# A change to a kernel

A Trainium2 kernel in raw Bass. Each change is traced through the code before it is run; then its result is given, and at the end why.

## The inputs

From the reference program:

~~~python
D_MODEL = 2048
BATCH = 1
SEQ = 256
DEPTH = 1
MOBA_HEADS = 8
MOBA_HEAD_DIM = 128
MOBA_WIDTH = MOBA_HEADS * MOBA_HEAD_DIM
MOBA_BLOCK = 256
MOBA_TOPK = 3
MOBA_Q_CHUNK = 64
PARTIAL_ROPE_DIM = MOBA_HEAD_DIM // 4
MLA_HEADS = 8
MLA_NOPE_DIM = 128
MLA_ROPE_DIM = 64
MLA_V_DIM = 128
MLA_Q_RANK = 512
MLA_KV_RANK = 256
MLA_WIDTH = MLA_HEADS * MLA_V_DIM
MLA_Q_BLOCK = 128
ROPE_THETA = 500000.0
D_FF = -(-8 * D_MODEL // (3 * 256)) * 256
EPS = 1e-6
N_BRANCHES = 2
IN_SIZES = (MOBA_WIDTH, MOBA_WIDTH, MOBA_WIDTH, MLA_Q_RANK, MLA_KV_RANK, MLA_ROPE_DIM, N_BRANCHES * D_MODEL)
IN_COLS = sum(IN_SIZES)
GLA_HEADS = 4
GLA_DK = 128
GLA_DV = 256
GLA_RANK = 16
GLA_TAU = 16.0
GLA_CHUNK = 64
DIFF_HEADS = 4
DIFF_DQK = 128
DIFF_DV = 2 * DIFF_DQK
Q_BLOCK = 128
D_FF_2 = 5632
CONV_W = 3
GLA_QK = GLA_HEADS * GLA_DK
GLA_V = GLA_HEADS * GLA_DV
DIFF_QK = DIFF_HEADS * 2 * DIFF_DQK
DIFF_V = DIFF_HEADS * DIFF_DV
MIX_WIDTH = GLA_V + DIFF_V
IN_COLS_2 = sum(IN_SPLITS)
def setup_inputs(seed=0):
    out = dict(first_inputs(seed))
    for name, value in second_inputs(seed + 1).items():
        if name != "x":
            out[name + "_2"] = value
    return out
def setup_inputs(seed=0):
    import zlib
    import numpy as np
    out = dict(_drawn_inputs(seed))
    spreads = {}
    factors = {'attn_norm': 5.311,
     'q_norm': 8.0,
     'kv_norm': 8.0,
     'b_alpha_2': 2.754,
     'lambda_q1_2': 8.0,
     'conv_b_2': 4.983,
     'ffn_norm': 8.0}
    for name, (base, spread) in spreads.items():
        noise = np.random.default_rng([zlib.crc32(name.encode()), seed]).standard_normal(out[name].shape)
        drawn = base * np.exp(spread * noise) if base else spread * noise
        out[name] = __import__('jax').numpy.asarray(drawn.astype(out[name].dtype))
    for name, factor in factors.items():
        out[name] = (out[name] * factor).astype(out[name].dtype)
    return out
~~~

## The kernel

This version passes the check below. Parts that the changes do not touch are left out, as marked.

~~~python
from contextlib import ExitStack
import numpy as np
import concourse.bass as bass
from concourse import mybir
F32 = mybir.dt.float32
F32R = mybir.dt.float32r
I32 = mybir.dt.int32
U16 = mybir.dt.uint16
ALU = mybir.AluOpType
ACT = mybir.ActivationFunctionType
AX = mybir.AxisListType
ds = bass.ds
P = 128
TT = 2
T = P * TT
W = 512
CK = 2
# ... lines 18 to 23 left out
KD = D // P
DT = D // W
DFF = 5632
KF = DFF // P
FT = DFF // W
# ... lines 29 to 43 left out
C2 = dict(gq=0, gk=512, gv=1024, gg=2048, ga=3072, dq=3088, dk=4112, dv=5136)
# ... lines 45 to 55 left out
LAMBDA_INIT = 0.2
A0, E0, H0, B0, R0, M0 = 0, 8192, 22528, 26624, 34816, 47104
END = 53200
# ... lines 59 to 65 stand in the diff
E_AGAIN = (7, 11)
E_FORMS = tuple(sorted(D_S2[:4] + E_AGAIN))
# ... lines 68 to 74 stand in the diff
    def __init__(self, no, run, stage, i, nk, forms, c0, g0, t0):
        self.no, self.run, self.stage, self.i, self.nk, self.forms = no, run, stage, i, nk, forms
        self.c0, self.g0, self.t0, self.par = c0, g0, t0, t0 % 2
        self.wide = stage in ("out", "ffn", "ffn2")
    def chunk(self, k, h):
        return self.c0 + 2 * k + h
    def set(self, k):
        return self.g0 + self.forms.index(k)
def places(runs):
    slots, prev, turn = [], [], []
    for order, (n, skips) in zip(PLACES, runs):
        at, start = 0, len(slots)
        for c in range(start, start + n):
            at += c in skips
            slot = order[at % 6]
            before = [b for b in range(start, c) if slots[b] == slot]
            prev.append(before[-1] if before else None)
# ... lines 92 to 137 left out
def two_blocks(nc, a, out):
    ctx = ExitStack()
    with ctx:
# ... lines 141 to 145 left out
        def at(name, word, shape, dt=F32):
            return nc.alloc_sbuf_tensor_at(name, [P] + shape, dt, offset=base + 4 * word)
        xa = [at("xa_hi", A0, [KD, T], F32R), at("xa_lo", A0 + 4096, [KD, T], F32R)]
        xb = [at("xb_hi", B0, [KD, T], F32R), at("xb_lo", B0 + 4096, [KD, T], F32R)]
# ... lines 150 to 155 left out
        xf = at("xf", f0, [3, 2, 4, P], F32R)
        xf_raw = at("xf_raw", f0, [3, 2, 4, P])
        xo = at("xo", M0 + 2048, [1, 2, 4, P], F32R)
        xo_raw = at("xo_raw", M0 + 2048, [1, 2, 4, P])
# ... lines 160 to 280 left out
        f_hi, f_lo, f_used = sem("f_hi"), sem("f_lo"), sem("f_used")
        t1_ok, t2_ok, t3_ok, t4_ok = sem("t1_ok"), sem("t2_ok"), sem("t3_ok"), sem("t4_ok")
        t_hi, t_lo, t_used = sem("t_hi"), sem("t_lo"), sem("t_used")
        xf_sum, xf_hi, xf_lo = sem("xf_sum"), sem("xf_hi"), sem("xf_lo")
# ... lines 285 to 369 left out
        order = [
            ("qkv", 6, KD, 0), ("gate0", 4, KD, 0), ("cq", 1, KD, 1), ("ckv", 1, KD, 1),
            ("uq", 3, 4, 0), ("ukv", 4, 2, 0),
            ("gate1", 4, KD, 0), ("branch", 8, 8, 4), ("out", 0, KD, 4), ("ffn", 0, KD, FT),
            ("down", 0, KF, 4), ("in2a", 2, KD, 0), ("ga", 1, CK, 0), ("in2b", NB, KD, 4),
            ("o2", 4, KD, 0), ("ffn2", 2 * F_FIRST, KD, FT), ("down2", 0, KF, 0)]
        n_chunk = n_tile = 0
        n_item = 0
        for name, tiles, k, items in order:
            PH[name] = (n_chunk, n_tile, n_item, k // CK)
            n_chunk += tiles * k // CK + (name == "ffn2")
            n_tile += tiles if name != "ga" else 0
            n_item += items
        SQ = dict(x=2, c=3, h=7, f=11, x2=13, m0=17, m1=18, x3=20, g0=23, g1=24)
# ... lines 384 to 390 left out
        for run, stages_of in enumerate((("out", "ffn", "down"), ("ffn2", "down2"))):
            tile0 = PH[stages_of[0]][1]
# ... lines 393 to 403 stand in the diff
        run_b, run_c = runs
        n_ffn = FT - F_FIRST
# ... lines 406 to 408 left out
        ffn_b = run_b[3:-2]
        d0, d1, e0, e1 = run_b[-2], run_b[-1], run_c[-2], run_c[-1]
        ends = [r[-1].chunk(r[-1].nk - 1, 1) + 1 for r in runs]
# ... lines 412 to 415 left out
        F_OLD2 = PH["ffn2"][0] + 2 * F_FIRST * KD // CK
        def last_in(slot, run=0):
            return max(c for c in range(ends[run]) if f_slot[c] == slot) + 1
        def old_use(p, c):
            start = (F_OLD, F_OLD2)[p.run]
            return max(n for n in range(start - RING, start) if n % RING // 2 == f_slot[c] % 2) + 1
        def evictions(run, par):
# ... lines 423 to 432 stand in the diff
            if p.wide:
                return tf[:, p.set(k) % 2], tf_raw[:, p.set(k) % 2]
# ... lines 435 to 442 left out
        def turns(item):
            i2, i3 = PH["ffn"][2], PH["down"][2]
            return item + 1 - (FT if item >= i3 else 0)
# ... lines 446 to 448 left out
        def needs(c, t):
            if c < RING:
                return HALVES.index((t, c // 2)) + 1
            return HALVES.index((1, c // 2)) + 1
# ... lines 453 to 455 left out
        def _(sp):
# ... lines 457 to 507 left out
            def turn_plane(m, h, t):
                sp.wait_ge(planes_ok, 2 * m + h + 1)
                if m:
                    sp.wait_ge(ff_out, m)
# ... lines 512 to 521 stand in the diff
                sp.wait_ge(planes2_ok[j], 2 * m + 2)
                sp.dma_start(tplanes2[j][:, h, :, t * P:(t + 1) * P], planes2[j][:, h, t, :], transpose=True)\
                    .then_inc(planes2_turned[j], 16)
            def beside_chunk2(p, k, h):
# ... lines 526 to 532 stand in the diff
                    for h in range(2):
                        c = p.chunk(k, h)
                        slot = f_slot[c]
# ... lines 536 to 539 left out
                        w, col = {"out": (w_out, (2 * p.i + h) * W), "ffn": ((w_gate, w_up)[h], p.i * W), "down": (w_down, (2 * p.i + h) * W),
                                  "ffn2": (w_f2, h * DFF + p.i * W), "down2": (w_fo2, (2 * p.i + h) * W)}[p.stage]
                        sp.dma_start(wf_raw[:, slot, 1, :, :], w[:, CK * k:CK * k + CK, col:col + W])\
                            .then_inc(f_in[slot], 16)
                        (beside_chunk2 if p.run else beside_chunk)(p, k, h)
# ... lines 545 to 563 left out
            couple("ffn2", w_f2, w_f2, 0, DFF, KD, F_FIRST)
# ... lines 565 to 574 left out
        def _(pe):
# ... lines 576 to 646 left out
            def plain(phase, k, x, n_pairs, sides=None, item=None):
                n0, t0, _, per = PH[phase]
# ... lines 649 to 656 left out
            def couple(phase, k, xs, n_pairs, hooks, sides=None, k0=(0, 0)):
                n0, t0, _, per = PH[phase]
# ... lines 659 to 757 left out
            n0, t0, _, per = PH["qkv"]
# ... lines 759 to 771 left out
            for c in range(per):
                for t in range(TT):
                    if c == 0 and t == 0:
                        continue
                    for h in {(1, 0): (2,), (1, 1): (3,), (2, 0): (4,), (2, 1): (5,),
                              (3, 0): (6,), (3, 1): (7,)}.get((c, t), ()):
# ... lines 778 to 787 left out
            tile(Count(n0), per, KD, xa, tiles_of(t0 + 1), (t0 + 1) % 2)
            with pe.Fori(1, 3) as i:
                for j in range(2):
                    tile(Count(n0, i, 2 * per), j * per, KD, xa, tiles_of(t0 + j, i, 2), (t0 + j) % 2)
            n0, t0, _, per = PH["gate0"]
            for j in range(4):
                tile(Count(n0), j * per, KD, xa, tiles_of(t0 + j), (t0 + j) % 2,
                     beside=lambda c, j=j: moba_steps(j * per + c))
            n0, t0, i0, per = PH["cq"]
            tile(Count(n0), 0, KD, xa, tiles_of(t0), t0 % 2, beside=lambda c: moba_steps(4 * per + c))
            n0, t0, _, per = PH["ckv"]
            tile(Count(n0), 0, KD, xa, tiles_of(t0), t0 % 2, width=W_CKV,
                 hook={4: lambda: turn(i0, stg, 0)})
            n0, t0, _, per = PH["uq"]
# ... lines 802 to 807 left out
            n0, t0, _, per = PH["ukv"]
# ... lines 809 to 823 left out
            n0, t0, _, per = PH["gate1"]
            for j in range(4):
# ... lines 826 to 831 left out
                tile(Count(n0), j * per, KD, xa, tiles_of(t0 + j), (t0 + j) % 2, beside=beside)
            i0 = PH["branch"][2]
            n0, t0, _, per = PH["branch"]
            for i in pairs(pe, DT):
                n = Count(n0, i, 2 * per)
                if isinstance(i, int):
                    pe.wait_ge(y_done, MH)
                    tile(n, 0, 8, xb, tiles_of(t0), t0 % 2, beside=lambda c: mla_steps(4 * KD // CK + c))
                    pe.wait_ge(y_done, 2 * MH)
                else:
                    tile(n, 0, 8, xb, tiles_of(t0, i, 2), t0 % 2)
                tile(n, per, 8, xb, tiles_of(t0 + 1, i, 2), (t0 + 1) % 2, k0=8,
                     hook=None if isinstance(i, int) else {0: lambda: turn(i + (i0 - 1), stg, 0)})
            i1, i2 = PH["out"][2], PH["ffn"][2]
# ... lines 846 to 851 left out
            def touch(p, name, begun):
# ... lines 853 to 855 left out
                first = p is runs[p.run][0]
                if name in ("c11", "c21") and not {"c11", "c21"} & (begun - {name}):
                    if first:
                        pe.wait_ge(acc_free[p.par], evictions(p.run, p.par))
                    else:
                        pe.wait_ge(tile_sum, 4 * p.no - 2)
                if name in ("c12", "c22") and not {"c12", "c22"} & (begun - {name}):
                    if first:
                        pe.wait_ge(acc_free[1 - p.par], evictions(p.run, 1 - p.par))
                    else:
                        pe.wait_ge(tile_sum, 4 * p.no)
                turned_out = FT if p.run and not p.wide else 0
# ... lines 868 to 879 left out
                return True
            def operand(p, kb, t):
                x = xa if p.stage == "out" else xb if p.wide else [ff_hi, ff_lo]
# ... lines 883 to 889 stand in the diff
                return [operand(p, 2 * k, 1)] + [[ef[:, D_S.index(k), j, f, :] for j in range(2)] for f in range(3)]
            def strassen(p, k, begun):
                ca, cb, g = p.chunk(k, 0), p.chunk(k, 1), p.set(k)
                end = k == p.forms[-1]
                late = "c11" not in begun
                sa, sb = f_slot[ca], f_slot[cb]
                b11, b21 = ([wf[:, sa, j, kk, :] for j in range(2)] for kk in range(2))
                t3, b22 = ([wf[:, sb, j, kk, :] for j in range(2)] for kk in range(2))
                tt = t_set(p, k)[0]
                t1, t2, t4 = ([tt[:, j, f, :] for j in range(2)] for f in range(3))
                (c11, c21), (c12, c22) = results_of(p)
                form = forms(p, k)
                a11, a12, a22 = operand(p, 2 * k, 0), operand(p, 2 * k + 1, 0), operand(p, 2 * k + 1, 1)
                pe.wait_ge(f_lo, ca + 1)
                product(bank_p1, a11, *b11, touch(p, "p1", begun), end)
                if not late:
# ... lines 906 to 912 stand in the diff
                    pe.wait_ge(ef_lo, len(D_S) * p.run + D_RUNS[p.run].index(k) + 1)
                product(bank_q7, form[FD], *t3, touch(p, "q7", begun), end)
                if not late:
                    product(c12, form[FG], *b22, False, False).then_inc(f_used, 1)
                pe.wait_ge(t_lo, g + 1)
                product(bank_q5, form[FE], *t1, touch(p, "q5", begun), end)
                product(bank_q6, form[FF_], *t2, touch(p, "q6", begun), end)
                if late:
                    product(c11, a12, *b21, touch(p, "c11", begun), False).then_inc(f_used, 1)
                    product(c12, form[FG], *b22, touch(p, "c12", begun), False).then_inc(f_used, 1)
                product(c21, a22, *t4, touch(p, "c21", begun), False).then_inc(t_used, 1)
            def plain_pair(p, k, begun, between=None):
                end = k == p.nk - 1
# ... lines 926 to 942 left out
            for p in run_b:
                begun = set()
                for k in range(p.nk):
# ... lines 946 to 950 left out
                    if p is out1 and k == p.nk - 1:
# ... lines 952 to 958 left out
                    if p is d0 and k % 2 == 0:
                        pe.wait_ge(side, i2 + k // 2 + 1)
                    if p is d1 and k == p.nk - 1:
# ... lines 962 to 964 left out
                    if k in p.forms:
                        strassen(p, k, begun)
# ... lines 967 to 969 left out
            n0, t0, _, per = PH["in2a"]
            pe.wait_ge(tile_sum, 4 * len(run_b) - 2)
            tile(Count(n0), 0, KD, xb, tiles_of(t0), t0 % 2, sides=i3,
                 hook={2: lambda: turn(i3 + 2, strip(2), 0), 3: lambda: turn(i3 + 3, strip(3), 1)})
            pe.wait_ge(tile_sum, 4 * len(run_b))
            tile(Count(n0), per, KD, xb, tiles_of(t0 + 1), (t0 + 1) % 2)
            n1 = PH["ga"][0]
            pe.wait_ge(lo_ready, n1 + 1)
            for kb in range(KD):
                o = misf[1][0:GR, 0:T]
                wh, wl = (x[:, n1 % RING, kb, 0:GR] for x in (hi_ga, lo_ga))
                nc.tensor.matmul(o, wh, xb[0][:, kb, :], start=kb == 0, stop=False)
                nc.tensor.matmul(o, wl, xb[0][:, kb, :], start=False, stop=False)
                last = nc.tensor.matmul(o, wh, xb[1][:, kb, :], start=False, stop=kb == KD - 1)
# ... lines 984 to 989 left out
            n0, t0, _, per = PH["in2b"]
# ... lines 991 to 1068 left out
            n0, t0, _, per = PH["o2"]
# ... lines 1070 to 1092 left out
            n0, t0, _, per = PH["ffn2"]
# ... lines 1094 to 1127 left out
        def _(act):
# ... lines 1129 to 1171 left out
            n0, t0, _, per = PH["qkv"]
# ... lines 1173 to 1240 left out
            def head_out(n, s, head0=MH):
                nc.scalar.activation(xb[0][:, head0 + 2 * n + s, :], misf[s][:, 0:T], ACT.Copy).then_inc(y_hi, 1)
# ... lines 1243 to 1248 left out
            n0, t0, _, per = PH["gate0"]
# ... lines 1250 to 1298 left out
            n0, t0, _, per = PH["gate1"]
# ... lines 1300 to 1330 left out
            def x_form_hi(stage, q):
                act.wait_ge(xf_sum, forms_due(stage, q))
# ... lines 1333 to 1342 left out
            def f_hi_of(p, k, h):
                c = p.chunk(k, h)
                act.wait_ge(f_in[f_slot[c]], 16 * f_turn[c])
                if f_prev[c] is None:
                    act.wait_ge(chunk_used, old_use(p, c))
                if k in p.forms and h == 1:
                    act.wait_ge(t3_ok, p.set(k) + 1)
                nc.scalar.activation(wf[:, f_slot[c], 0, :, :], wf_raw[:, f_slot[c], 1, :, :], ACT.Copy)\
                    .then_inc(f_hi, 1)
            def t_hi_of(p, k):
                tt, tr = t_set(p, k)
                act.wait_ge(t4_ok, p.set(k) + 1)
                nc.scalar.activation(tt[:, 0, :, :], tr[:, 1, :, :], ACT.Copy).then_inc(t_hi, 1)
# ... lines 1356 to 1372 left out
            def ff_split_hi(m, run=0):
                act.wait_ge(ff_out, FT * run + m + 1)
                act.wait_ge(ef_sum, len(D_S) * run + sum(k // 2 <= m for k in D_RUNS[run]))
                nc.scalar.activation(ff_hi[:, 4 * m:4 * m + 4, :], ff_raw[:, 4 * m:4 * m + 4, :], ACT.Copy)\
                    .then_inc(hi_side, 1)
                for q, k in enumerate(D_RUNS[run]):
                    if k // 2 == m:
                        dst, src = (ef4, ef4_raw) if run else (ef, ef_raw)
                        nc.scalar.activation(dst[:, q, 0, :, :], src[:, q, 1, :, :], ACT.Copy).then_inc(ef_hi, 1)
            def p1_copy(p):
                act.wait_ge(t_used, p.set(p.forms[-1]) + 1)
                if p.stage == "ffn2":
                    act.wait_ge(staged, stages(PH["ffn2"][2] + p.i - 1))
                elif p is e0:
                    act.wait_ge(ff_out, 2 * FT)
                elif p is e1:
                    act.wait_ge(tile_sum, 4 * (e0.no + 1))
                elif p in ffn_b:
                    act.wait_ge(staged, stages(i2 + p.i - 1))
                elif p in (out1, f0):
                    act.wait_ge(staged, stages(i1 + 2 * p.no - 2))
                elif p is d1:
                    act.wait_ge(staged, stages(i3 + 1))
                nc.scalar.activation(sums_of(p)[0][:, 0, :], misf[0][:, 0:W], ACT.Copy).then_inc(p1_out, 1)
            def first_chunks(p):
                f_hi_of(p, 0, 0)
                f_hi_of(p, 0, 1)
                if 0 in p.forms:
                    t_hi_of(p, 0)
# ... lines 1402 to 1408 left out
            def x2_hi(j, pair):
                side_hi(i3 + j, xb, 4 * j, [gfin[:, 4 * j + q:4 * j + q + 1] for q in range(4)], pair=pair)
# ... lines 1411 to 1418 left out
            side_hi(i1 - 1, xa, 4 * (DT - 1))
# ... lines 1420 to 1422 left out
            t_hi_of(out0, 3)
# ... lines 1424 to 1428 left out
            t_hi_of(out0, 5)
            for k, h in ((6, 1), (7, 0), (7, 1)):
                f_hi_of(out0, k, h)
            p1_copy(out0)
# ... lines 1433 to 1435 left out
            t_hi_of(out1, 3)
# ... lines 1437 to 1441 left out
            t_hi_of(out1, 5)
# ... lines 1443 to 1445 left out
            p1_copy(out1)
# ... lines 1447 to 1457 left out
            x_form_hi("ffn", 0)
            h_squares(2)
            f_hi_of(f0, 4, 1)
            x_form_hi("ffn", 1)
# ... lines 1462 to 1467 left out
            x_form_hi("ffn", 2)
# ... lines 1469 to 1472 left out
            f_hi_of(f1, 2, 0)
            for p in ffn_b:
# ... lines 1475 to 1493 stand in the diff
                    ff_split_hi(1)
                first_chunks(after)
# ... lines 1496 to 1498 left out
            for p in (d0, d1):
                for k in range(2, p.nk):
# ... lines 1501 to 1503 left out
                    if p is d0 and k == 2:
                        gates_on(ffn_b[-1])
                    if p is d0 and k in (3, 5):
                        plane_copy(FT - 1, k // 4)
                    if p is d0 and k == 11:
                        ff_copy(FT - 1)
                    if p is d0 and k % 2 == 0 and k // 2 + 1 < FT:
# ... lines 1511 to 1513 left out
                    if k in p.forms:
                        t_hi_of(p, k)
                p1_copy(p)
                if p is d0:
# ... lines 1518 to 1520 left out
            n0, t0, _, per = PH["in2a"]
# ... lines 1522 to 1587 left out
            for j in range(NB):
                for c in range(per):
# ... lines 1590 to 1612 left out
                    if g == 77:
                        side_hi(i4, xa, 0, gains(V_DIF, 2) * 2, 1)
                    if not early:
                        split(Count(n0), g)
            def last_heads(c):
                attention_steps(NB * KD // CK + c, DIFF_FIRST, 2 * MH, db, diff_out, True)
                split(Count(PH["o2"][0]), c)
                if c == 1:
                    side_hi(i4 + 1, xa, 4, gains(V_GLA, 2) * 2, 1)
# ... lines 1622 to 1625 left out
                if c == 4:
                    side_hi(i4 + 2, xa, 8, gains(V_DIF, 2) * 2, 0)
                if c == 6:
                    side_hi(i4 + 3, xa, 12, gains(V_GLA, 2) * 2, 1)
# ... lines 1630 to 1648 left out
            n0, t0, i6, per = PH["ffn2"]
            def x3_hi(h):
                half_hi(h, HALVES, xb, x3_turned, x3_hi_ok, V_PRE3)
# ... lines 1652 to 1666 left out
            for c in range(2 * per):
                for h in X3_AT.get(c, ()):
# ... lines 1669 to 1681 left out
                if c in (11, 13, 15):
                    x_form_hi("ffn2", (c - 11) // 2)
# ... lines 1684 to 1692 left out
            def plane_copy2(m, j, h):
                act.wait_ge(staged, stages(PH["ffn2"][2] + m) - 1 + j)
                nc.scalar.activation(planes2[j][:, h, :, :], halves_of((stg, stg2)[j][:, :, :])[h], ACT.Copy)\
                    .then_inc(planes2_ok[j], 1)
            def joined(m, j):
                act.wait_ge(planes2_turned[j], 64 * (m + 1))
                act.wait_ge(ff_out, FT + m)
# ... lines 1700 to 1702 left out
            def turned_copy(m, pair):
                act.wait_ge((a_turned, b_turned)[pair], 1)
                act.wait_ge(ff_out, FT + m)
# ... lines 1706 to 1722 left out
            f_hi_of(run_c[0], 1, 1)
            f_hi_of(run_c[0], 2, 0)
            for p in run_c[:n_ffn]:
# ... lines 1726 to 1751 stand in the diff
                    ff_split_hi(1, 1)
                f_hi_of(after, 0, 0)
                f_hi_of(after, 0, 1)
                if 0 in after.forms:
                    t_hi_of(after, 0)
# ... lines 1757 to 1760 left out
            for k in range(2, e0.nk):
# ... lines 1762 to 1764 left out
                if k == 4:
                    turned_copy(FT - 1, 0)
                    turned_copy(FT - 1, 1)
                if k == 2:
                    joined(FT - 2, 1)
                    scaled(run_c[n_ffn - 1])
                    tap(FT - 2)
                if k == 3:
                    gelu(FT - 2)
                if k in e0.forms:
                    t_hi_of(e0, k)
                if k == 6:
                    tap(FT - 1)
                if k == 12:
                    gelu(FT - 1)
                if k % 2 == 0 and k // 2 + 1 < FT:
                    ff_split_hi(k // 2 + 1, 1)
            p1_copy(e0)
# ... lines 1783 to 1789 left out
            first_chunks(e1)
            f_hi_of(e1, 1, 1)
            f_hi_of(e1, 2, 0)
            for k in range(2, e1.nk):
                if k != 2:
                    f_hi_of(e1, k, 0)
                f_hi_of(e1, k, 1)
# ... lines 1797 to 1802 left out
                if k in e1.forms:
                    t_hi_of(e1, k)
                if k == e1_sum:
                    p1_copy(e1)
            nc.scalar.activation(rs_tmp[:, 0:1], ident[:, 0:1], ACT.Sqrt)
            for t in range(TT):
                act.wait_ge(squares, SQ["g0"] + t - 1)
                for q, (h, c0, c1) in enumerate(last_parts[t]):
                    act.wait_ge(down2_sum, 2 * t + q + 1)
                    last = square(sums_of(e1)[h][:, t, c0:c1], tail_junk[:, h, c0:c1],
# ... lines 1813 to 1816 left out
        def _(dve):
# ... lines 1818 to 1892 left out
            n0, t0, _, per = PH["qkv"]
# ... lines 1894 to 1976 left out
            def moba_out(n, s):
                V.tensor_tensor(xb[1][:, 2 * n + s, :], misf[s][:, 0:T], xb[0][:, 2 * n + s, :].bitcast(F32),
                                ALU.subtract).then_inc(y_done, 1)
            n0, t0, _, per = PH["gate0"]
# ... lines 1981 to 2031 left out
            def head_out(n, s, head0=MH):
                y = head0 + 2 * n + s
                V.tensor_tensor(xb[1][:, y, :], misf[s][:, 0:T], xb[0][:, y, :].bitcast(F32), ALU.subtract)\
# ... lines 2035 to 2037 left out
            n0, t0, _, per = PH["gate1"]
# ... lines 2039 to 2061 left out
            for i in pairs(dve, DT):
                n = Count(n0, i, 2 * per)
                first = isinstance(i, int)
                for c in range(2 * per):
# ... lines 2066 to 2070 left out
                    if not first and c == 7:
                        side_lo(i + (i0 - 1), xa, i * 4 - 4)
# ... lines 2073 to 2075 left out
                                dve.wait_ge(acc_free[par], 2 * ((t0 + 1 - par) // 2))
                        results(n, per - 1)
                        gated(t0 % 2, stg, i * W)
# ... lines 2079 to 2085 stand in the diff
                chain.step(V.tensor_tensor(tmp, x[0][:, 2 * k:2 * k + 2, :].bitcast(F32),
                                           x[1][:, 2 * k:2 * k + 2, :].bitcast(F32), ALU.add))
                a11, a21 = (tmp[:, 0, t * P:(t + 1) * P] for t in range(2))
                a12, a22 = (tmp[:, 1, t * P:(t + 1) * P] for t in range(2))
                out = [x_place(stage, q)[1][:, 1, j, :] for j in range(4)]
# ... lines 2091 to 2094 left out
            def x_form_lo(stage, q):
                dve.wait_ge(xf_hi, forms_due(stage, q))
                x, raw_x = x_place(stage, q)
                V.tensor_tensor(x[:, 1, :, :], raw_x[:, 1, :, :], x[:, 0, :, :].bitcast(F32), ALU.subtract)\
                    .then_inc(xf_lo, 1)
            def sums(p, k):
                ca, cb, g = p.chunk(k, 0), p.chunk(k, 1), p.set(k)
                sa, sb, tr = f_slot[ca], f_slot[cb], t_set(p, k)[1]
                dve.wait_ge(f_in[sa], 16 * f_turn[ca])
                dve.wait_ge(f_in[sb], 16 * f_turn[cb])
                if not p.wide:
                    dve.wait_ge(t_used, g)
                elif g >= 2:
                    dve.wait_ge(t_used, g - 1)
                b11, b21 = (wf_raw[:, sa, 1, kk, :] for kk in range(2))
                b12, b22 = (wf_raw[:, sb, 1, kk, :] for kk in range(2))
                f1, f2, f4 = (tr[:, 1, f, :] for f in range(3))
                V.tensor_tensor(f1, b11, b12, ALU.add).then_inc(t1_ok, 1)
                V.tensor_tensor(b12, b12, b22, ALU.add).then_inc(t3_ok, 1)
                yield
                dve.wait_ge(t1_ok, g + 1)
                V.tensor_tensor(f2, f1, b22, ALU.add).then_inc(t2_ok, 1)
                dve.wait_ge(t2_ok, g + 1)
                V.tensor_tensor(f4, f2, b21, ALU.add).then_inc(t4_ok, 1)
                yield
            def f_lo_of(p, k, h):
                c = p.chunk(k, h)
                dve.wait_ge(f_hi, c + 1)
                V.tensor_tensor(wf[:, f_slot[c], 1, :, :], wf_raw[:, f_slot[c], 1, :, :],
                                wf[:, f_slot[c], 0, :, :].bitcast(F32), ALU.subtract).then_inc(f_lo, 1)
            def t_lo_of(p, k):
                tt, tr = t_set(p, k)
                dve.wait_ge(t_hi, p.set(k) + 1)
                V.tensor_tensor(tt[:, 1, :, :], tr[:, 1, :, :], tt[:, 0, :, :].bitcast(F32), ALU.subtract)\
                    .then_inc(t_lo, 1)
            def strassen(p, k):
                for _ in sums(p, k):
                    pass
                dve.wait_ge(t4_ok, p.set(k) + 1)
                f_lo_of(p, k, 0)
                f_lo_of(p, k, 1)
                t_lo_of(p, k)
# ... lines 2137 to 2143 left out
            def middle_end(p):
                du, us = sums_of(p)
                dve.wait_ge(x_ok, p.no + 1)
                V.tensor_tensor(us[:, 1, :], misf[1][:, 0:W], du[:, 1, :], ALU.add).then_inc(y_ok, 1)
            def finish(p):
                du = sums_of(p)[0]
                out = stg if p is e0 else du
                dve.wait_ge(f_used, p.chunk(p.nk - 1, 0) + 1)
                if not p.forms:
# ... lines 2153 to 2158 left out
            def finish_up(p):
                us = sums_of(p)[1]
                out = stg2 if p is e0 else us
                dve.wait_ge(f_used, p.chunk(p.nk - 1, 1) + 1)
                if not p.forms:
# ... lines 2164 to 2182 left out
            def ff_forms(m, run=0):
                for q, k in enumerate(D_RUNS[run]):
                    if k // 2 == m:
                        dve.wait_ge(ff_out, FT * run + m + 1)
# ... lines 2187 to 2190 left out
                        if run:
# ... lines 2192 to 2196 left out
            def ff_split_lo(m, run=0):
                dve.wait_ge(hi_side, (i2, PH["ffn2"][2])[run] + m + 1)
                V.tensor_tensor(ff_lo[:, 4 * m:4 * m + 4, :], ff_raw[:, 4 * m:4 * m + 4, :],
                                ff_hi[:, 4 * m:4 * m + 4, :].bitcast(F32), ALU.subtract).then_inc(side, 1)
                for q, k in enumerate(D_RUNS[run]):
                    if k // 2 == m:
                        dve.wait_ge(ef_hi, len(D_S) * run + q + 1)
                        dst, src = (ef4, ef4_raw) if run else (ef, ef_raw)
                        V.tensor_tensor(dst[:, q, 1, :, :], src[:, q, 1, :, :], dst[:, q, 0, :, :].bitcast(F32),
                                        ALU.subtract).then_inc(ef_lo, 1)
            def x2_lo(j, pair):
                side_lo(i3 + j, xb, 4 * j, [gfin[:, 4 * j + q:4 * j + q + 1] for q in range(4)], pair=pair)
            i3 = PH["down"][2]
            def h_lo(j):
# ... lines 2211 to 2228 stand in the diff
            results(Count(F_OLD), -1)
            mix(Count(odd + 2 * (DT - 1)), D + (DT - 1) * W, lambda: f_lo_of(out0, 0, 1))
            x_form_lo("out", 0)
# ... lines 2232 to 2236 left out
            side_lo(i1 - 1, xa, 4 * (DT - 1))
            strassen(out0, 3)
# ... lines 2239 to 2242 left out
            strassen(out0, 5)
# ... lines 2244 to 2254 left out
            strassen(out1, 3)
# ... lines 2256 to 2258 left out
            strassen(out1, 5)
# ... lines 2260 to 2263 left out
            middle_end(out1)
# ... lines 2265 to 2280 left out
            x_forms("ffn", 0)
            f_lo_of(f0, 3, 1)
            f_lo_of(f0, 4, 0)
            x_form_lo("ffn", 0)
            f_lo_of(f0, 4, 1)
            dve.wait_ge(side, i1 + 2)
            x_forms("ffn", 1)
            f_lo_of(f0, 5, 0)
            x_form_lo("ffn", 1)
# ... lines 2290 to 2293 left out
            x_forms("ffn", 2)
            f_lo_of(f0, 6, 1)
            x_form_lo("ffn", 2)
            f_lo_of(f0, 7, 0)
            f_lo_of(f0, 7, 1)
            for done in (p1_out, v_ok, x_ok, y_ok):
                V.engine_nop().then_inc(done, 1)
# ... lines 2301 to 2322 stand in the diff
                    f_lo_of(after, 0, 1)
                    finish(p)
                    f_lo_of(after, 1, 0)
                    finish_up(p)
                    ff_forms(2)
            for p in (d0, d1):
                for k in range(1, p.nk):
                    if k == 1:
                        f_lo_of(p, 1, 1)
                        if p is d0:
                            gated_up(ffn_b[-1])
                        else:
                            new_strip(d0, 1)
                    elif k in p.forms:
                        strassen(p, k)
# ... lines 2338 to 2340 left out
                    if p is d0 and k % 2 == 0 and k // 2 + 1 < FT:
# ... lines 2342 to 2344 left out
                middle_end(p)
                if p is d0:
# ... lines 2347 to 2352 left out
            n0, t0, _, per = PH["in2a"]
# ... lines 2354 to 2479 left out
            for j in range(NB):
                for c in range(per):
# ... lines 2482 to 2512 left out
                    if g == 77:
                        side_lo(i4, xa, 0, gains(V_DIF, 2) * 2, 1)
                    if due(g, GLA_FIRST, GLA_PERIOD, 4, GH) is None:
                        split(Count(n0), g)
            def last_heads(c):
                diff_steps(NB * KD // CK + c)
                split(Count(PH["o2"][0]), c)
                if c == 1:
                    side_lo(i4 + 1, xa, 4, gains(V_GLA, 2) * 2, 1)
# ... lines 2522 to 2527 left out
                if c == 4:
                    side_lo(i4 + 2, xa, 8, gains(V_DIF, 2) * 2, 0)
                if c == 6:
                    side_lo(i4 + 3, xa, 12, gains(V_GLA, 2) * 2, 1)
# ... lines 2532 to 2558 left out
            n0, t0, i6, per = PH["ffn2"]
# ... lines 2560 to 2564 left out
            def x3_lo(h):
                half_lo(h, HALVES, xb, x3_hi_ok, x3_side, V_PRE3)
# ... lines 2567 to 2586 left out
            for c in range(2 * per):
                for h in X3_AT.get(c, ()):
# ... lines 2589 to 2591 left out
                if c in (10, 12, 14):
                    x_forms("ffn2", (c - 10) // 2)
                if c in (12, 14):
                    x_form_lo("ffn2", (c - 12) // 2)
# ... lines 2596 to 2625 left out
            V.engine_nop().then_inc(chunk_used, 1)
            f_lo_of(run_c[0], 0, 1)
            f_lo_of(run_c[0], 1, 0)
# ... lines 2629 to 2665 stand in the diff
                    f_lo_of(after, 0, 1)
                    finish(p)
                    f_lo_of(after, 1, 0)
                    finish_up(p)
                    ff_forms(2, 1)
            for k in range(1, e0.nk):
                if k == 1:
                    f_lo_of(e0, 1, 1)
                elif k in e0.forms:
                    strassen(e0, k)
# ... lines 2676 to 2678 left out
                if k == 2:
                    taps(FT - 2, 1)
                    taps(FT - 2, 2)
                if k == 3:
                    gated_conv(FT - 2)
                if k in (7, 11):
                    taps(FT - 1, 1 if k == 7 else 2)
                if k == 14:
                    gated_conv(FT - 1)
                if k % 2 == 0 and k // 2 + 1 < FT:
# ... lines 2689 to 2691 left out
            middle_end(e0)
            f_lo_of(e1, 0, 0)
            f_lo_of(e1, 0, 1)
            finish(e0)
            f_lo_of(e1, 1, 0)
# ... lines 2697 to 2704 left out
            def forms_again(k, used):
                dve.wait_ge(t_used, used)
                tmp = sums_of(e1)[1][:, 0, :].rearrange("p (a b) -> p a b", a=2)
# ... lines 2708 to 2720 left out
            for k in range(1, e1.nk):
                if k == 1:
                    f_lo_of(e1, 1, 1)
                elif k in e1.forms:
                    strassen(e1, k)
                else:
                    f_lo_of(e1, k, 0)
                    f_lo_of(e1, k, 1)
                if k + 4 == E_AGAIN[0]:
                    forms_again(E_AGAIN[0], e0.set(D_S2[AGAIN_PLACE]) + 1)
                if k + 3 == E_AGAIN[0]:
                    forms_again_lo(1)
                if k + 2 == E_AGAIN[1]:
                    forms_again(E_AGAIN[1], e1.set(E_AGAIN[0]) + 1)
# ... lines 2735 to 2738 left out
                if k == e1_sum:
                    middle(e1)
                    middle_end(e1)
            d_sum, u_sum = sums_of(e1)
            def part_sum(t, h):
                dst, par = (d_sum, u_sum)[h], (e1.par, 1 - e1.par)[h]
                dve.wait_ge(y_ok, e1.no + 1)
# ... lines 2746 to 2784 left out
        def _(pool):
# ... lines 2786 to 2868 left out
            pool.wait_ge(t_used, e1.set(D_S2[1]) + 1)
# ... lines 2870 to 2887 left out
~~~

## The check

Each version is built for the chip and then run in the instruction-level simulator with its race detector on. The run must end, and the outputs must be finite and agree with the reference within bounds. A version can fail by a data race, a semaphore race, a deadlock, NaN or inf, wrong values, a read of memory that it has not written, or a refusal by the build. The simulator fills memory that was never written with NaN and refuses most reads of bytes that still belong to an earlier tile.

## Change 1, to the kernel above

~~~diff
--- before.py
+++ after.py
@@ -59,7 +59,8 @@
 V_ATT, V_Q, V_KV, V_FFN, V_FIN, V_PRE2, V_PRE3, V_BAL, V_GLA, V_DIF, V_ROWS = 0, 16, 20, 22, 38, 54, 70, 86, 90, 92, 94
 V_CW, V_CB = 94, 94 + 3 * KF
 V_ALL = V_CB + KF
-F_S = (0, 3, 5)
+S_K = dict(out=(0, 3, 5), ffn=(0, 2, 4), ffn2=(0, 2, 4))
+S_AT = dict(out=(3, 1, 2), ffn=(0, 1, 2), ffn2=(0, 1, 2))
 D_S = (4, 7, 10, 13, 16, 19)
 D_S2 = (5, 9, 13, 16, 19)
 D_RUNS = (D_S, D_S2)
@@ -68,7 +69,6 @@
 PLACES = ((1, 0, 3, 5, 2, 4), (0, 1, 2, 4, 3, 5))
 F_FIRST = 1
 O_S = (3, 5)
-X_ORDERS = ((0, 1, 2), (0, 1, 2), (0, 1, 2))
 E_S = ()
 FD, FE, FF_, FG = 0, 1, 2, 3
 class Pair:
@@ -393,11 +393,11 @@
             for stage in stages_of:
                 first = F_FIRST if stage == "ffn2" else 0
                 for i in range(first, dict(out=DT // 2, ffn=FT, ffn2=FT, down=DT // 2, down2=DT // 2)[stage]):
-                    nk, forms = KD // CK, F_S
+                    nk, forms = KD // CK, S_K.get(stage)
                     if stage in ("down", "down2"):
                         nk, forms = KF // CK, E_FORMS if stage == "down2" and i else D_RUNS[run]
                     elif i == first:
-                        forms = dict(out=O_S, ffn=E_S, ffn2=F_S[1:])[stage]
+                        forms = dict(out=O_S, ffn=E_S, ffn2=S_K["ffn2"][1:])[stage]
                     p = Pair(sum(map(len, runs)), run, stage, i, nk, forms, c, g, tile0)
                     runs[run].append(p)
                     c, g = c + 2 * p.nk, g + len(p.forms)
@@ -423,10 +423,11 @@
             n = PH["ffn2"][1] + 2 * F_FIRST if run else PH["out"][1]
             return 2 * len(range(par, n, 2))
         def forms_due(stage, q):
-            at = ("out", "ffn", "ffn2").index(stage)
-            return len(F_S) * at + X_ORDERS[at].index(q) + 1
+            before = ("out", "ffn", "ffn2").index(stage)
+            return sum(len(S_K[s]) for s in ("out", "ffn", "ffn2")[:before]) + q + 1
         def x_place(stage, q):
-            return (xo[:, 0], xo_raw[:, 0]) if stage == "out" and q == 0 else (xf[:, q], xf_raw[:, q])
+            j = S_AT[stage][q]
+            return (xo[:, 0], xo_raw[:, 0]) if j == 3 else (xf[:, j], xf_raw[:, j])
         def sums_of(p):
             return (dsum, usum) if p.wide else (dsum_d, usum_d)
         def t_set(p, k):
@@ -512,10 +513,13 @@
                 sp.dma_start(tplanes[:, h, :, t * P:(t + 1) * P], planes[:, h, t, :], transpose=True)\
                     .then_inc(planes_turned, 16)
             def beside_chunk(p, k, h):
-                if p in ffn_b and k == 7:
-                    turn_plane(p.i - 1, 0, h)
-                if (p in ffn_b[1:] or p is d0) and k == 0:
-                    turn_plane(FT - 2 if p is d0 else p.i - 2, 1, h)
+                if p in ffn_b and (k, h) == (7, 0):
+                    turn_plane(p.i - 1, 0, 0)
+                if p in ffn_b and (k, h) == (7, 1):
+                    turn_plane(p.i - 1, 0, 1)
+                    turn_plane(p.i - 1, 1, 0)
+                if (p in ffn_b[1:] or p is d0) and (k, h) == (0, 1):
+                    turn_plane(FT - 2 if p is d0 else p.i - 2, 1, 1)
                 if p is d0 and k in (8, 9):
                     turn_plane(FT - 1, k - 8, h)
             def turn_plane2(m, j, h, t):
@@ -526,7 +530,7 @@
                 if p.stage == "ffn2" and k >= 6:
                     turn_plane2(p.i - 1, 0, k - 6, h)
                 m = FT - 2 if p is e0 else p.i - 2
-                if p.run and p is not e1 and m >= 0 and k < 2:
+                if p.run and p is not e1 and m >= 0 and (k, h) in ((0, 0), (0, 1), (1, 0), (1, 1)):
                     turn_plane2(m, 1, k, h)
             def pair_chunks(p):
                 for k in range(p.nk):
@@ -883,7 +887,7 @@
                 return [x[j][:, kb, t * P:(t + 1) * P] for j in range(2)]
             def forms(p, k):
                 if p.wide:
-                    return [[x_place(p.stage, F_S.index(k))[0][:, j, f, :] for j in range(2)] for f in range(4)]
+                    return [[x_place(p.stage, S_K[p.stage].index(k))[0][:, j, f, :] for j in range(2)] for f in range(4)]
                 if p.run:
                     place = AGAIN_PLACE if p is e1 and k in E_AGAIN else D_S2.index(k)
                     return [[ef4[:, place, j, f, :] for j in range(2)] for f in range(4)]
@@ -906,7 +910,7 @@
                     product(c11, a12, *b21, False, False).then_inc(f_used, 1)
                 pe.wait_ge(f_lo, cb + 1)
                 if p.wide and p.i <= p.run + 1:
-                    pe.wait_ge(xf_lo, forms_due(p.stage, F_S.index(k)))
+                    pe.wait_ge(xf_lo, forms_due(p.stage, S_K[p.stage].index(k)))
                 if p is e1 and k in E_AGAIN:
                     pe.wait_ge(again_lo, E_AGAIN.index(k) + 1)
                 if p in (d0, e0):
@@ -1475,19 +1479,20 @@
                 gates_on(run_b[p.no - 1])
                 f_hi_of(p, 2, 1)
                 f_hi_of(p, 3, 0)
+                t_hi_of(p, 2)
                 f_hi_of(p, 3, 1)
                 f_hi_of(p, 4, 0)
-                t_hi_of(p, 3)
                 plane_copy(p.i - 1, 0)
                 f_hi_of(p, 4, 1)
                 f_hi_of(p, 5, 0)
+                t_hi_of(p, 4)
                 plane_copy(p.i - 1, 1)
                 f_hi_of(p, 5, 1)
                 f_hi_of(p, 6, 0)
-                t_hi_of(p, 5)
-                for k, h in ((6, 1), (7, 0), (7, 1)):
-                    f_hi_of(p, k, h)
+                f_hi_of(p, 6, 1)
                 p1_copy(p)
+                f_hi_of(p, 7, 0)
+                f_hi_of(p, 7, 1)
                 after = run_b[p.no + 1]
                 if after is d0:
                     ff_split_hi(0)
@@ -1726,26 +1731,28 @@
                 f_hi_of(p, 2, 1)
                 if p.i > F_FIRST:
                     tap(p.i - 2)
+                f_hi_of(p, 3, 0)
+                t_hi_of(p, 2)
+                if p.i > F_FIRST:
                     joined(p.i - 2, 1)
                     scaled(run_c[p.i - F_FIRST - 1])
-                f_hi_of(p, 3, 0)
                 f_hi_of(p, 3, 1)
                 f_hi_of(p, 4, 0)
-                t_hi_of(p, 3)
+                f_hi_of(p, 4, 1)
                 plane_copy2(p.i - 1, 0, 0)
-                f_hi_of(p, 4, 1)
+                f_hi_of(p, 5, 0)
+                t_hi_of(p, 4)
                 plane_copy2(p.i - 1, 0, 1)
                 if p.i > F_FIRST:
                     gelu(p.i - 2)
-                f_hi_of(p, 5, 0)
+                f_hi_of(p, 5, 1)
                 plane_copy2(p.i - 1, 1, 0)
-                f_hi_of(p, 5, 1)
+                f_hi_of(p, 6, 0)
+                f_hi_of(p, 6, 1)
+                p1_copy(p)
                 plane_copy2(p.i - 1, 1, 1)
-                f_hi_of(p, 6, 0)
-                t_hi_of(p, 5)
-                for k, h in ((6, 1), (7, 0), (7, 1)):
-                    f_hi_of(p, k, h)
-                p1_copy(p)
+                f_hi_of(p, 7, 0)
+                f_hi_of(p, 7, 1)
                 after = run_c[p.i - F_FIRST + 1]
                 if after is e0:
                     ff_split_hi(0, 1)
@@ -2079,7 +2086,7 @@
                     split(n, c)
             i1, i2 = PH["out"][2], PH["ffn"][2]
             def x_forms(stage, q):
-                k, x, n = F_S[q], xa if stage == "out" else xb, forms_due(stage, q)
+                k, x, n = S_K[stage][q], xa if stage == "out" else xb, forms_due(stage, q)
                 if n > 1:
                     dve.wait_ge(xf_sum, n - 1)
                 tmp = usum[:, 0, :].rearrange("p (a b) -> p a b", a=2)
@@ -2211,18 +2218,24 @@
                 side_lo(i1 + j, xb, 4 * j, gains(V_FFN + 4 * j), pair=j % 2)
             def to_next(p):
                 after = run_b[p.no + 1]
-                more = sums(after, 0)
-                next(more)
-                if p.forms:
-                    middle_end(p)
-                next(more)
-                dve.wait_ge(t4_ok, after.set(0) + 1)
-                f_lo_of(after, 0, 0)
+                if p not in ffn_b:
+                    more = sums(after, 0)
+                    next(more)
+                    if p.forms:
+                        middle_end(p)
+                    next(more)
+                    dve.wait_ge(t4_ok, after.set(0) + 1)
+                    f_lo_of(after, 0, 0)
+                else:
+                    f_lo_of(after, 0, 0)
+                    for _ in sums(after, 0):
+                        pass
+                    dve.wait_ge(t4_ok, after.set(0) + 1)
                 f_lo_of(after, 0, 1)
                 t_lo_of(after, 0)
-                f_lo_of(after, 1, 0)
                 finish(p)
                 finish_up(p)
+                f_lo_of(after, 1, 0)
             x_forms("out", 0)
             f_lo_of(out0, 0, 0)
             x_forms("out", 1)
@@ -2301,22 +2314,22 @@
             to_next(f0)
             for p in ffn_b:
                 f_lo_of(p, 1, 1)
-                f_lo_of(p, 2, 0)
+                strassen(p, 2)
                 gated_up(run_b[p.no - 1])
-                f_lo_of(p, 2, 1)
-                strassen(p, 3)
-                f_lo_of(p, 4, 0)
-                f_lo_of(p, 4, 1)
-                strassen(p, 5)
-                for k in (6, 7):
+                f_lo_of(p, 3, 0)
+                f_lo_of(p, 3, 1)
+                strassen(p, 4)
+                for k in (5, 6):
                     f_lo_of(p, k, 0)
                     f_lo_of(p, k, 1)
                 middle(p)
+                middle_end(p)
+                f_lo_of(p, 7, 0)
+                f_lo_of(p, 7, 1)
                 after = run_b[p.no + 1]
                 if after.stage == "ffn":
                     to_next(p)
                 else:
-                    middle_end(p)
                     ff_split_lo(0)
                     ff_split_lo(1)
                     f_lo_of(after, 0, 0)
@@ -2629,37 +2642,36 @@
             x_form_lo("ffn2", 2)
             for p in run_c[:n_ffn]:
                 f_lo_of(p, 1, 1)
-                f_lo_of(p, 2, 0)
+                strassen(p, 2)
                 if p.i > F_FIRST:
                     taps(p.i - 2, 1)
-                f_lo_of(p, 2, 1)
+                f_lo_of(p, 3, 0)
                 if p.i > F_FIRST:
                     taps(p.i - 2, 2)
-                strassen(p, 3)
-                f_lo_of(p, 4, 0)
-                f_lo_of(p, 4, 1)
+                f_lo_of(p, 3, 1)
+                strassen(p, 4)
+                f_lo_of(p, 5, 0)
+                f_lo_of(p, 5, 1)
                 if p.i > F_FIRST:
                     gated_conv(p.i - 2)
-                strassen(p, 5)
-                for k in (6, 7):
-                    f_lo_of(p, k, 0)
-                    f_lo_of(p, k, 1)
+                f_lo_of(p, 6, 0)
+                f_lo_of(p, 6, 1)
                 middle(p)
+                middle_end(p)
+                f_lo_of(p, 7, 0)
+                f_lo_of(p, 7, 1)
                 after = run_c[p.i - F_FIRST + 1]
                 if after.wide:
-                    more = sums(after, 0)
-                    next(more)
-                    middle_end(p)
-                    next(more)
+                    f_lo_of(after, 0, 0)
+                    for _ in sums(after, 0):
+                        pass
                     dve.wait_ge(t4_ok, after.set(0) + 1)
-                    f_lo_of(after, 0, 0)
                     f_lo_of(after, 0, 1)
                     t_lo_of(after, 0)
-                    f_lo_of(after, 1, 0)
                     finish(p)
                     finish_up(p)
+                    f_lo_of(after, 1, 0)
                 else:
-                    middle_end(p)
                     ff_split_lo(0, 1)
                     ff_split_lo(1, 1)
                     f_lo_of(after, 0, 0)
~~~

### Trace

1. The diff, hunk by hunk.
 - `F_S` becomes `S_K` (out 0,3,5; ffn and ffn2 0,2,4). `S_AT` gives the xo/xf places and `X_ORDERS` goes.
 - Pair construction: the first ffn2 pair has forms (2,4), out pairs keep `O_S`, f0 keeps `E_S`.
 - `forms_due` and `x_place` are rewritten (semaphores xf_sum, xf_hi, xf_lo; buffers xo, xf).
 - SP: transposes of `planes` move to other chunks; the run-1 condition is respelled.
 - PE: `forms` and the xf_lo wait use `S_K`.
 - ACT ffn and ffn2 loops: `t_hi_of` for k = 2 and 4, `p1_copy` ahead of chunk 7, `joined` and `plane_copy2` moved.
 - DVE: `x_forms` index; `to_next` gains a branch for ffn_b; both ffn loops use strassen at 2 and 4; `middle_end` comes earlier; the run-1 tail starts with `f_lo_of(after, 0, 0)`; `f_lo_of(after, 1, 0)` follows `finish_up`.

2. Names and counts. `forms_due("out",0)` = 1, ("ffn",0) = 4, ("ffn2",2) = 9, the same as 3*at + q + 1 before. `S_AT["out"][0]` = 3 selects xo; q = 1, 2 select xf 1, 2; ffn and ffn2 use xf 0, 1, 2. These are the old places. For down stages `S_K.get` returns None, but the next line assigns the forms. Counts close.

3. Do the new k values read strips that are not ready? k = 2 reads xb rows 4 and 5, k = 4 reads 8 and 9. Old k = 3 and 5 read 6, 7 and 10, 11. Each pair sits in the same strip of four (1 and 2), and `dve.wait_ge(side, i1 + 2)` still stands before ffn form 1. Closed for ffn. The exact ffn2 readiness lines are left out, but the strip is the same.

4. SP planes. For pair i = 1, chunk (7,0) issues (m=0, h=0, t=0), and (7,1) issues (0,0,1) and (0,1,0). Pair i = 2 at (0,1) issues (0,1,1). That is four transposes, 64 increments per m, as `joined` uses in run 1. For the last, d0 at (0,1) issues (FT-2,1,1). The earlier (m,1,0) needs `planes_ok` 2m+2, raised by `plane_copy(p.i - 1, 1)` after f_hi(5,0) and t_hi(4), whose chunks SP has already issued. It also needs `ff_out` m; the transpose closing the previous m went out at (0,1), well before. No cycle appears. The run-1 condition lists all four (k,h), so it is unchanged.

5. ACT against DVE in an ffn pair. ACT: f_hi(2,1) waits `t3_ok` set(2)+1. DVE: f_lo(1,1), then strassen(2), whose `sums` raises t3_ok before any f_lo of k = 2. Then ACT f_hi(3,0), t_hi(2) meets t4_ok and DVE t_lo(2) continues. At k = 4: f_hi(4,1) waits t3_ok, DVE reaches strassen(4) after f_lo(3,1), and ACT has done f_hi(3,1). Closed. In run 1, gelu comes after t_hi(4), which follows taps 2 on DVE; gated_conv follows f_lo(5,1) while ACT issues gelu before f_hi(5,1). No cycle.

6. `p1_copy` before chunk 7: it waits `t_used` set(4)+1, the last product of the last form k = 4, so the P1 bank is complete. `middle_end` waits `x_ok` p.no+1. Its exact producer line is left out; the order middle, then middle_end is kept.

7. The tails. Old run-0 order: `sums` entirely, `dve.wait_ge(t4_ok, after.set(0) + 1)`, then `f_lo_of(after, 0, 0)`. New for ffn_b: `f_lo_of(after, 0, 0)`, then `for _ in sums(after, 0)`. What do the two touch? `f_lo_of` writes `wf[:, f_slot[c], 1, :, :]` from `wf_raw[:, f_slot[c], 1, :, :]` minus plane 0. `sums` reads `b11, b21 = (wf_raw[:, sa, 1, kk, :] ...)` with sa = f_slot[after.chunk(0,0)], the same slot.

8. Are `wf` and `wf_raw` one memory? Their allocation is left out. The DMA fills `wf_raw[:, slot, 1]`, ACT writes `wf[:, slot, 0]` from it, and PE takes hi and lo as `wf[:, sa, j]`, j = 0, 1. A `_raw` name is a float32 view of its float32r tensor, as `xf` and `xf_raw`, both at f0, show; index 1 on the raw side makes sense only so. The subtraction is in place: plane 1 holds raw weights before it and the low remainder after it.

9. Example: p = ffn_b[0] (i = 1), after i = 2, forms (0,2,4). c = after.chunk(0,0). `dve.wait_ge(f_hi, c + 1)`, then DVE writes slot f_slot[c], plane 1, raising f_lo to c+1. Then `sums` waits `f_in[sa]`, which the load had to meet before f_hi c+1; `f_in[sb]`, another slot's DMA; and `t_used` g-1, which counts T products of older sets and none using this f_lo. No wait on f_lo c+1 stands on DVE. Next, `V.tensor_tensor(f1, b11, b12, ALU.add)` reads the plane just written.

10. Does queue order cover that? The Trainium skill's VectorE page says that the DRAIN does not make a same-engine read after write safe and that AWS's compiler treats one as needing a semaphore. The code itself waits `t1_ok` on DVE before reading f1. Nothing orders this write and read, so it is a data race on SBUF.

11. Were it ordered, the value would be wrong as well: f1 = lo(b11) + b12 in place of b11 + b12, and later f4 takes lo(b21). The T products would lose the main part of b11 and b21. The chunk (0,1) loss does not occur, since its f_lo follows t4_ok.

12. The same lines stand in the run-1 tail for `after.wide`. `strassen` at k = 2 and 4 keeps sums, t4_ok, then f_lo and is sound. `finish` before f_lo(after,1,0) needs PE's f_used of p's last chunk, whose f_lo(7,1) came earlier.

13. Weighing: the in-place split ahead of the sums is met on every schedule, at the first ffn_b pair whose next pair is ffn. The race detector meets the unordered write and read before any output is compared. The forecast is a data race.

Verdict before the run: it fails with a data race (chance of passing: 4 in 100).

### Result

The version failed with a data race.

~~~text
RaceCondition: Single-core race (core 0)
READ(wf_raw_75) without proper synchronization with prior op WRITE(wf_74) which is DVE instruction #600, but this READ is only synchronized with DVE instructions through #595.
Prior Instruction I-18846 : DVE TensorTensor wait:S[f_hi]>=65 out=[dt.float32r@wf_74_set+5120:[[12288, 128], [1, 1024]]] in=[dt.float32@wf_raw_75_set+5120:[[12288, 128], [1, 1024]], dt.float32@wf_74_set+4096:[[12288, 128], [1, 1024]]] op=AluOpType.subtract  update:S[f_lo]++1
Current Instruction I-18850 : DVE TensorTensor wait:S[t_used]>=7 out=[dt.float32@tf_raw_65_set+1536:[[6144, 128], [1, 512]]] in=[dt.float32@wf_raw_75_set+5120:[[12288, 128], [1, 512]], dt.float32@wf_raw_75_set+9216:[[12288, 128], [1, 512]]] op=AluOpType.add  update:S[t1_ok]++1
~~~

## Trying a fix

Steps 7 to 10 found this fault. The write is `f_lo_of(after, 0, 0)`: `f_hi` 65 gives chunk 64, plane at 5120. The read is f1's add in `sums`, `t_used` 7, set 8. Restore the split after `t4_ok`, in the run-1 tail too (step 12).

~~~diff
--- before.py
+++ after.py
@@ -2228,8 +2228,8 @@
                     f_lo_of(after, 0, 0)
                 else:
-                    f_lo_of(after, 0, 0)
                     for _ in sums(after, 0):
                         pass
                     dve.wait_ge(t4_ok, after.set(0) + 1)
+                    f_lo_of(after, 0, 0)
                 f_lo_of(after, 0, 1)
                 t_lo_of(after, 0)
@@ -2663,8 +2663,8 @@
                 after = run_c[p.i - F_FIRST + 1]
                 if after.wide:
-                    f_lo_of(after, 0, 0)
                     for _ in sums(after, 0):
                         pass
                     dve.wait_ge(t4_ok, after.set(0) + 1)
+                    f_lo_of(after, 0, 0)
                     f_lo_of(after, 0, 1)
                     t_lo_of(after, 0)
~~~

With the split behind `t4_ok`, every read of the raw b11 and b21 has finished before `f_lo_of(after, 0, 0)` overwrites them, in both runs. No count changes, and `sums` waits for nothing that the moved split raises, so no cycle arises. What remains is a second fault hidden behind the first, in the moved plane transposes, `p1_copy` or `joined`, whose waits partly stand in left-out lines. The printed waits close, so a pass is the likelier end. Chance of passing: 77 in 100.

The patched version passed the check.

The pass confirms the cause named for the reported pair and the order restored there. The `run_c` hunk passed only together with the first; that it is needed is read from the same lines in that tail, not shown by a run of its own. The patched version was not run on a chip. The patch cures the fault. It gives up the split of chunk (0,0) ahead of the sums and keeps the rest of the change. The printed code shows no further place to mend.

## Why change 1 failed

The rule that decides the case starts from the VectorE page of the Trainium skill, by which the DRAIN does not make a same-engine read after a write safe: on VectorE such a read needs a wait or an explicit drain. The race detector enforces it.

Before the change these lines were protected by their order. Both halves of `sums` ran, then the wait for `t4_ok`, then the split. `t4_ok` follows the last read of `b21`, and `t1_ok` and `t2_ok` chain the earlier reads.

A chip would be harmed: the T products would be wrong even in perfect order.

The trace in hindsight. The forecast was right. Steps 7 to 10 decided it: the in-place split before its own sums, with no wait on it. Step 8 inferred the aliasing because the allocation is left out; the message settles it, because it sets a read of `wf_raw_75` against a write of `wf_74` at the same offset 5120.

Step 1 is false in "out pairs keep `O_S`": only the first out pair takes it, and the second takes `S_K["out"]`, three forms. The sets before the failing pair's next one are thus 2+3+0+3 = 8, which agrees with the message. Step 12 names the wrong chunk for `finish`: its printed wait is for chunk (7,0), `p.chunk(p.nk - 1, 0) + 1`, and it is `finish_up` that waits for the last chunk, (7,1).

Steps 3 (ffn2 readiness), 6 (the producer of `x_ok`) and 12 (the body of `finish`) rest partly on left-out lines. The wrong sums of step 11 and the second place in step 12 are gone from the patched version. Its pass also clears the doubts about transposes and `p1_copy` in the simulator.

To carry over. When a change moves an in-place high/low split relative to sums that read the raw data, check through the aliased names that every raw read comes before the split. A raw read placed after the split gets the low part, and with neither a semaphore wait nor an explicit drain between the two it also races. In `sums` the add into `b12` overwrites what the add for `f1` has just read, with no wait between them, and the patched version passes the check with it; that pass shows nothing for other overwrites.
